# A change to a kernel

A Trainium2 kernel in Tile. Each change is traced through the code before it is run; then its result is given, and at the end why.

## The inputs

From the reference program:

~~~python
D_MODEL = 1024
BATCH = 1
SEQ = 2048
DEPTH = 1
MEM_LEN = 256
HEAD_DIM = 64
CHUNK = 128
A_GROUPS = 4
A_WIDTH = D_MODEL // 2
A_GROUP_W = A_WIDTH // A_GROUPS
SWA_HEADS = 4
SWA_KV_HEADS = 2
SWA_WIDTH = SWA_HEADS * HEAD_DIM
SWA_KV_WIDTH = SWA_KV_HEADS * HEAD_DIM
WINDOW = 128
MEM_HEADS = 4
MEM_WIDTH = MEM_HEADS * HEAD_DIM
MIX_WIDTH = A_WIDTH + SWA_WIDTH + MEM_WIDTH
IN_WIDTH = 2 * A_WIDTH + SWA_WIDTH + 2 * SWA_KV_WIDTH + MEM_WIDTH + MIX_WIDTH
N_BUCKETS = 32
MAX_DISTANCE = 128
EPS = 1e-6
NEG = -1e30
kernel_name = "hymba_gmlp_swa_sink_memxattn_layer"
_drawn_inputs = setup_inputs
def setup_inputs(seed: int = 0) -> dict:
    key = jax.random.key(seed)
    ks = jax.random.split(key, 16)
    f32 = jnp.float32
    x = jax.random.normal(ks[0], (BATCH, SEQ, D_MODEL), f32)
    mem = jax.random.normal(ks[1], (BATCH, MEM_LEN, D_MODEL), f32)
    pre_norm_g = 1.0 + 0.05 * jax.random.normal(ks[2], (DEPTH, D_MODEL), f32)
    post_norm_g = 1.0 + 0.05 * jax.random.normal(ks[3], (DEPTH, D_MODEL), f32)
    mem_norm_g = 1.0 + 0.05 * jax.random.normal(ks[4], (DEPTH, D_MODEL), f32)
    w_in = jax.random.normal(ks[5], (DEPTH, D_MODEL, IN_WIDTH), f32) * D_MODEL ** -0.5
    w_mem_kv = jax.random.normal(ks[6], (DEPTH, D_MODEL, 2 * MEM_WIDTH), f32) * D_MODEL ** -0.5
    v_norm_g = 1.0 + 0.05 * jax.random.normal(ks[7], (DEPTH, A_WIDTH), f32)
    v_norm_b = 0.02 * jax.random.normal(ks[8], (DEPTH, A_WIDTH), f32)
    w_spatial = jax.random.normal(ks[9], (DEPTH, A_GROUPS, CHUNK, CHUNK), f32) * CHUNK ** -0.5
    b_spatial = 1.0 + 0.1 * jax.random.normal(ks[10], (DEPTH, A_GROUPS, CHUNK), f32)
    attn_sinks = 0.5 * jax.random.normal(ks[11], (DEPTH, SWA_HEADS), f32)
    rel_bias = 0.5 * jax.random.normal(ks[12], (N_BUCKETS, SWA_HEADS), f32)
    w_out = jax.random.normal(ks[13], (DEPTH, MIX_WIDTH, D_MODEL), f32) * MIX_WIDTH ** -0.5
    return {"x": x, "mem": mem, "pre_norm_g": pre_norm_g, "post_norm_g": post_norm_g,
            "mem_norm_g": mem_norm_g, "w_in": w_in, "w_mem_kv": w_mem_kv,
            "v_norm_g": v_norm_g, "v_norm_b": v_norm_b, "w_spatial": w_spatial,
            "b_spatial": b_spatial, "attn_sinks": attn_sinks, "rel_bias": rel_bias,
            "w_out": w_out}
def setup_inputs(seed=0):
    import zlib
    import numpy as np
    out = dict(_drawn_inputs(seed))
    spreads = {}
    factors = {'mem_norm_g': 8.0,
     'v_norm_g': 16.544,
     'v_norm_b': 42.891,
     'attn_sinks': 64.0,
     'b_spatial': 5.411,
     'rel_bias': 8.0}
    for name, (base, spread) in spreads.items():
        noise = np.random.default_rng([zlib.crc32(name.encode()), seed]).standard_normal(out[name].shape)
        drawn = base * np.exp(spread * noise) if base else spread * noise
        out[name] = __import__('jax').numpy.asarray(drawn.astype(out[name].dtype))
    for name, factor in factors.items():
        out[name] = (out[name] * factor).astype(out[name].dtype)
    return out
~~~

## The kernel

This version passes the check below.

~~~python
import math
from contextlib import ExitStack
import concourse.bass as bass
import concourse.tile as tile
from concourse import mybir
from concourse.masks import make_identity
from concourse._compat import with_exitstack
F32 = mybir.dt.float32
F32R = mybir.dt.float32r
AF = mybir.ActivationFunctionType
ALU = mybir.AluOpType
AX = mybir.AxisListType
P = 128
D = 1024
KC = D // P
SEQ = 2048
TS = 512
NT = SEQ // TS
MEM = 256
EPS = 1e-6
NEG = -1e30
GELU_A = 0.044715
GELU_C = math.sqrt(2.0 / math.pi)
SCRATCH = 1024
SCALE = 64 ** -0.5
U_V, U_SV, U_K, U_Q, U_MQ, U_Z, U_U, U_O, U_MK, U_MV = 0, 4, 5, 6, 8, 10, 18, 22, 30, 32
N_UNITS = 34
@with_exitstack
def kernel_body(
    ctx: ExitStack,
    tc: tile.TileContext,
    x: bass.AP,
    xT: bass.AP,
    mem: bass.AP,
    memT: bass.AP,
    wst: bass.AP,
    cols: bass.AP,
    gpost: bass.AP,
    vnb: bass.AP,
    wspT: bass.AP,
    bsp: bass.AP,
    sinks: bass.AP,
    rel: bass.AP,
    hot: bass.AP,
    out: bass.AP,
):
    nc = tc.nc
    PSUM = bass.MemoryType.PSUM
    cp = ctx.enter_context(tc.tile_pool(name="cp", bufs=1))
    wp = ctx.enter_context(tc.tile_pool(name="wp", bufs=3))
    sp = ctx.enter_context(tc.tile_pool(name="sp", bufs=2))
    ps_mm = ctx.enter_context(tc.tile_pool(name="ps_mm", bufs=4, space=PSUM))
    ps_l = ctx.enter_context(tc.tile_pool(name="ps_l", bufs=2, space=PSUM))
    ps_t = ctx.enter_context(tc.tile_pool(name="ps_t", bufs=2, space=PSUM))
    dram = ctx.enter_context(tc.tile_pool(name="dram", bufs=1, space=bass.MemoryType.DRAM))
    def f32(ap):
        return ap.bitcast(F32)
    def split(hi, lo, src, lo_engine=None):
        nc.scalar.copy(hi, src)
        (lo_engine or nc.vector).tensor_tensor(lo, src, f32(hi), ALU.subtract)
    order = []
    for t in range(NT):
        order += [(U_V + j, t) for j in range(4)] + [(U_SV, t), (U_K, t), (U_Q, t), (U_Q + 1, t)]
        if t == 0:
            order += [(U_MK, t), (U_MK + 1, t), (U_MV, t), (U_MV + 1, t)]
        order += [(U_MQ, t), (U_MQ + 1, t), (U_Z + 4, t), (U_Z + 5, t), (U_U, t), (U_Z, t), (U_U + 1, t),
                  (U_Z + 1, t), (U_Z + 6, t), (U_Z + 7, t), (U_U + 2, t), (U_Z + 2, t), (U_U + 3, t), (U_Z + 3, t)]
        order += [(U_O + j, t) for j in range(8)]
    ready = {}
    def load_unit(i):
        u, t = order[i]
        raw = wp.tile([P, D], F32, tag="wraw", name=f"wraw_{t}_{u}")
        nc.sync.dma_start(raw, wst[u])
        w = wp.tile([P, 2, D], F32R, tag="whl", name=f"whl_{t}_{u}")
        split(w[:, 0, :], w[:, 1, :], raw, nc.vector if i % 3 == 2 else nc.gpsimd)
        ready[u, t] = w
    def weight_unit(u, t):
        i = order.index((u, t))
        while len(loaded) < min(i + 3, len(order)):
            load_unit(len(loaded))
            loaded.append(1)
        return ready.pop((u, t))
    loaded = []
    def rms_rstd(ss, n, eps, name):
        c = ss.shape[-1]
        a = sp.tile([P, c], F32, tag=f"rs_a{c}", name=f"rsa_{name}")
        nc.vector.tensor_scalar(a, ss, 1.0 / n, eps, ALU.mult, ALU.add)
        r = sp.tile([P, c], F32, tag=f"rs_r{c}", name=f"rsr_{name}")
        nc.gpsimd.tensor_tensor(r, a, mhalf[:, :c], ALU.pow)
        return r
    ident = cp.tile([P, P], F32, name="ident")
    make_identity(nc, ident)
    mhalf = cp.tile([P, 4], F32, name="mhalf")
    nc.vector.memset(mhalf, -0.5)
    colt = cp.tile([P, 20], F32, name="colt")
    nc.sync.dma_start(colt, cols)
    g_pre, g_mem = colt[:, 0:8], colt[:, 8:16]
    hT = cp.tile([P, 2, KC, TS], F32R, name="hT")
    def prep_h(t):
        ss = sp.tile([P, 4], F32, tag="ss", name=f"ss_{t}")
        for i in range(4):
            xs = sp.tile([P, D], F32, tag="xs", name=f"xs_{t}_{i}", bufs=2)
            r0 = t * TS + i * P
            nc.sync.dma_start(xs, x[r0 : r0 + P, :])
            nc.scalar.activation(xs, xs, AF.Square, accum_out=ss[:, i : i + 1])
        rstd = rms_rstd(ss, D, EPS, f"x{t}")
        bc = ps_t.tile([P, TS], F32, tag="t", name=f"bc_{t}")
        for i in range(4):
            nc.tensor.matmul(bc[:, i * P : (i + 1) * P], rstd[:, i : i + 1].broadcast_to([P, P]),
                             ident, start=True, stop=True)
        bcs = sp.tile([P, TS], F32, tag="bcs", name=f"bcs_{t}", bufs=1)
        nc.vector.tensor_copy(bcs, bc)
        for k in range(KC):
            xk = sp.tile([P, TS], F32, tag="xk", name=f"xk_{t}_{k}", bufs=3)
            nc.sync.dma_start(xk, xT[t, k])
            nc.vector.scalar_tensor_tensor(xk, xk, g_pre[:, k : k + 1], bcs, ALU.mult, ALU.mult)
            split(hT[:, 0, k, :], hT[:, 1, k, :], xk)
    def group(w, tag):
        ps = ps_mm.tile([P, TS], F32, tag="mm", name=f"g_{tag}")
        n = 0
        for k in range(KC):
            for wi, hi in ((0, 0), (0, 1), (1, 0)):
                nc.tensor.matmul(ps, w[:, wi, k * P : (k + 1) * P], hT[:, hi, k, :],
                                 start=(n == 0), stop=(n == 3 * KC - 1))
                n += 1
        return ps
    prep_h(0)
    gpost_bc = cp.tile([P, D], F32, name="gpost_bc")
    vnb_bc = sp.tile([P, 512], F32, tag="e", name="vnb_bc", bufs=3)
    wsp = cp.tile([P, 4, P], F32, name="wsp")
    bsp_t = sp.tile([1, 512], F32, tag="e", name="bsp_t", bufs=3)
    sink_bc = cp.tile([P, 4], F32, name="sink_bc")
    nsink = cp.tile([P, 4], F32, name="nsink")
    rel_t = cp.tile([33, 4], F32, name="rel_t")
    hot_t = sp.tile([33, 383], F32, tag="a", name="hot_t", bufs=2)
    ones = cp.tile([1, P], F32, name="ones")
    addend = cp.tile([P, 4, P], F32, name="addend")
    g_v = cp.tile([P, 4], F32, name="g_v")
    bias = cp.tile([P, 4, 256], F32, name="bias")
    vec_d = dram.tile([4, P, 383], F32, name="vec_d")
    def load_constants():
        nc.sync.dma_start(wsp, wspT)
        nc.sync.dma_start(bsp_t, bsp)
        nc.sync.dma_start(rel_t, rel)
        nc.sync.dma_start(hot_t, hot)
        nc.sync.dma_start(vnb_bc, vnb.broadcast_to([P, 512]))
        nc.sync.dma_start(sink_bc, sinks.broadcast_to([P, 4]))
        nc.sync.dma_start(gpost_bc, gpost.broadcast_to([P, D]))
        nc.vector.memset(ones, 1.0)
        nc.vector.tensor_scalar(nsink, sink_bc, -1.0, None, ALU.mult)
        nc.vector.tensor_scalar(g_v, colt[:, 16:20], 0.25, None, ALU.mult)
        nc.gpsimd.affine_select(wsp, wsp, [[0, 4], [1, P]], ALU.is_ge, 0.0, base=0, channel_multiplier=-1)
        ad = ps_t.tile([P, 4, P], F32, tag="t", name="ad")
        for g in range(4):
            nc.tensor.matmul(ad[:, g, :], vnb_bc[:, g * P : (g + 1) * P], wsp[:, g, :], start=True, stop=False)
            nc.tensor.matmul(ad[:, g, :], ones, bsp_t[:, g * P : (g + 1) * P], start=False, stop=True)
        nc.vector.tensor_scalar(addend, ad, 0.25, None, ALU.mult)
        for h in range(4):
            bv = ps_t.tile([P, 383], F32, tag="t", name=f"bv_{h}")
            nc.tensor.matmul(bv, rel_t[:, h : h + 1].broadcast_to([33, P]), hot_t, start=True, stop=True)
            bvs = sp.tile([P, 383], F32, tag="e", name=f"bvs_{h}", bufs=3)
            nc.scalar.copy(bvs, bv)
            nc.sync.dma_start(vec_d[h], bvs)
        for h in range(4):
            flat = vec_d[h].rearrange("q i -> (q i)")
            skew = flat[127 : 127 + 127 * 382 + 383 - 127]
            src = bass.AP(tensor=skew.tensor, offset=skew.offset, ap=[[382, P], [1, 256]])
            nc.sync.dma_start(bias[:, h, :], src)
    MK = cp.tile([P, 4, 2, MEM], F32R, name="MK")
    MV = cp.tile([P, 2, 4, 2, 64], F32R, name="MV")
    def prep_memory():
        ssm = sp.tile([P, 2], F32, tag="ssm", name="ssm", bufs=1)
        for i in range(2):
            ms = sp.tile([P, D], F32, tag="xs", name=f"ms_{i}", bufs=2)
            nc.sync.dma_start(ms, mem[i * P : (i + 1) * P, :])
            nc.scalar.activation(ms, ms, AF.Square, accum_out=ssm[:, i : i + 1])
        rstd = rms_rstd(ssm, D, EPS, "mem")
        bc = ps_t.tile([P, MEM], F32, tag="t", name="bc_mem")
        for i in range(2):
            nc.tensor.matmul(bc[:, i * P : (i + 1) * P], rstd[:, i : i + 1].broadcast_to([P, P]),
                             ident, start=True, stop=True)
        bcs = sp.tile([P, MEM], F32, tag="bcs", name="bcs_mem", bufs=1)
        nc.vector.tensor_copy(bcs, bc)
        mT = sp.tile([P, 2, KC, MEM], F32R, tag="y", name="mT", bufs=1)
        for k in range(KC):
            mk_ = sp.tile([P, MEM], F32, tag="xk", name=f"mk_{k}", bufs=3)
            nc.sync.dma_start(mk_, memT[:, k, :])
            nc.vector.scalar_tensor_tensor(mk_, mk_, g_mem[:, k : k + 1], bcs, ALU.mult, ALU.mult)
            split(mT[:, 0, k, :], mT[:, 1, k, :], mk_)
        for u in range(4):
            w = weight_unit((U_MK if u < 2 else U_MV) + u % 2, 0)
            ps = ps_mm.tile([P, MEM], F32, tag="mm", name=f"gm_{u}")
            n = 0
            for k in range(KC):
                for wi, hi in ((0, 0), (0, 1), (1, 0)):
                    nc.tensor.matmul(ps, w[:, wi, k * P : (k + 1) * P], mT[:, hi, k, :],
                                     start=(n == 0), stop=(n == 3 * KC - 1))
                    n += 1
            if u < 2:
                for e in range(2):
                    h = 2 * u + e
                    src = ps[64 * e : 64 * e + 64, :]
                    for half in (0, 64):
                        split(MK[half : half + 64, h, 0, :], MK[half : half + 64, h, 1, :], src)
            else:
                mvs = sp.tile([P, MEM], F32, tag="e", name=f"mvs_{u}", bufs=3)
                nc.scalar.copy(mvs, ps)
                tp = ps_t.tile([P, 2, 2, 64], F32, tag="t", name=f"mvt_{u}")
                for i in range(2):
                    nc.tensor.transpose(tp[:, i].rearrange("p a b -> p (a b)"),
                                        mvs[:, i * P : (i + 1) * P], ident)
                hs = slice(2 * (u - 2), 2 * (u - 2) + 2)
                split(MV[:, :, hs, 0, :], MV[:, :, hs, 1, :], tp)
    KK = cp.tile([P, 2, 2, P + TS], F32R, name="KK")
    SV = cp.tile([P, 5, 2, 2, 64], F32R, name="SV")
    def split_heads(ps, tag, shape_tag):
        S = sp.tile([P, 2, TS], F32R, tag=shape_tag, name=f"S_{tag}", bufs=1)
        for e in range(2):
            split(S[0:64, e, :], S[64:128, e, :], ps[64 * e : 64 * e + 64, :])
        return S
    def split_heads_fix(ps, tag, shape_tag):
        S = sp.tile([P, 2, TS], F32R, tag=shape_tag, name=f"S_{tag}", bufs=1)
        for e in range(2):
            src = ps[64 * e : 64 * e + 64, :]
            nc.scalar.copy(S[0:64, e, :], src)
            nc.vector.tensor_tensor(S[64:128, e, :], src, f32(S[0:64, e, :]), ALU.subtract)
        return S
    def softmax_values(p, r, vals, tag):
        for e in range(2):
            nc.vector.tensor_scalar(p[:, e, :], p[:, e, :], r[:, e : e + 1], 0.5, ALU.mult, ALU.mult)
        tp = ps_t.tile([P, 2, 256], F32, tag="t", name=f"tp_{tag}")
        js = [j for j in range(2) if vals[j] is not None]
        for j in js:
            for e in range(2):
                nc.tensor.transpose(tp[:, j, e * P : (e + 1) * P], p[:, e, j * P : (j + 1) * P], ident)
        pT = sp.tile([P, 2, 2, 256], F32R, tag="pT", name=f"pT_{tag}")
        a, b = js[0], js[-1] + 1
        split(pT[:, 0, a:b, :], pT[:, 1, a:b, :], tp[:, a:b, :])
        o = ps_t.tile([P, 256], F32, tag="t", name=f"o_{tag}")
        n = 0
        for j in js:
            for s in range(2):
                nc.tensor.matmul(o, vals[j], pT[:, s, j, :], start=(n == 0), stop=(n == 2 * len(js) - 1))
                n += 1
        oh = sp.tile([64, 256], F32, tag="oh", name=f"oh_{tag}")
        nc.scalar.copy(oh, o[64:128, :])
        return o, oh
    def window_attention(t, c, S, O):
        nm = sp.tile([P, 4], F32, tag="nm", name=f"nm_{t}_{c}")
        den = sp.tile([P, 4], F32, tag="den", name=f"den_{t}_{c}")
        es = sp.tile([P, 4], F32, tag="es", name=f"es_{t}_{c}")
        first = t == 0 and c == 0
        Ls = []
        for kv in range(2):
            lg = ps_l.tile([P, 2, 256], F32, tag="l", name=f"l_{t}_{c}_{kv}")
            for e in range(2):
                for s in range(2):
                    nc.tensor.matmul(lg[:, e, :], S[kv][:, e, c * P : (c + 1) * P],
                                     KK[:, kv, s, c * P : c * P + 256], start=(s == 0), stop=(s == 1))
            L = sp.tile([P, 2, 256], F32, tag="L", name=f"L_{t}_{c}_{kv}", bufs=4)
            lo = P if first else 0
            if first:
                nc.gpsimd.memset(L[:, :, 0:P], NEG)
            nc.vector.scalar_tensor_tensor(L[:, :, lo:], lg[:, :, lo:], SCALE,
                                           bias[:, 2 * kv : 2 * kv + 2, lo:], ALU.mult, ALU.add)
            nc.vector.tensor_reduce(nm[:, 2 * kv : 2 * kv + 2], L, axis=AX.X, op=ALU.max, negate=True)
            Ls.append(L)
        nc.vector.tensor_tensor(nm, nm, nsink, ALU.min)
        nc.vector.tensor_tensor(es, sink_bc, nm, ALU.add)
        nc.scalar.activation(es, es, AF.Exp)
        for h in range(4):
            L = Ls[h // 2][:, h % 2, :]
            nc.scalar.activation(L, L, AF.Exp, bias=nm[:, h : h + 1], accum_out=den[:, h : h + 1])
        nc.vector.tensor_tensor(den, den, es, ALU.add)
        nc.vector.reciprocal(den, den)
        for kv in range(2):
            vals = [None if (first and j == 0) else SV[:, c + j, kv].rearrange("p a b -> p (a b)")
                    for j in range(2)]
            o, oh = softmax_values(Ls[kv], den[:, 2 * kv : 2 * kv + 2], vals, f"b{t}_{c}_{kv}")
            for e in range(2):
                nc.vector.tensor_tensor(O[kv][64 * e : 64 * e + 64, c * P : (c + 1) * P],
                                        o[0:64, e * P : (e + 1) * P], oh[:, e * P : (e + 1) * P], ALU.add)
    def memory_attention(t, h, S, O):
        for cc in range(2):
            lg = ps_l.tile([P, 2, 256], F32, tag="l", name=f"ml_{t}_{h}_{cc}")
            nm = sp.tile([P, 2], F32, tag="mnm", name=f"mnm_{t}_{h}_{cc}")
            den = sp.tile([P, 2], F32, tag="mden", name=f"mden_{t}_{h}_{cc}")
            for e in range(2):
                q0 = (2 * cc + e) * P
                for s in range(2):
                    nc.tensor.matmul(lg[:, e, :], S[:, h % 2, q0 : q0 + P], MK[:, h, s, :],
                                     start=(s == 0), stop=(s == 1))
            nc.vector.tensor_reduce(nm, lg, axis=AX.X, op=ALU.max, negate=True)
            nc.vector.tensor_scalar(nm, nm, SCALE, None, ALU.mult)
            p = sp.tile([P, 2, 256], F32, tag="L", name=f"mp_{t}_{h}_{cc}", bufs=4)
            for e in range(2):
                nc.scalar.activation(p[:, e, :], lg[:, e, :], AF.Exp, bias=nm[:, e : e + 1], scale=SCALE,
                                     accum_out=den[:, e : e + 1])
            nc.vector.reciprocal(den, den)
            vals = [MV[:, j, h].rearrange("p a b -> p (a b)") for j in range(2)]
            o, oh = softmax_values(p, den, vals, f"c{t}_{h}_{cc}")
            r0 = 64 * (h % 2)
            nc.vector.tensor_tensor(O[r0 : r0 + 64, 2 * cc * P : 2 * (cc + 1) * P], o[0:64, :], oh, ALU.add)
    def gelu2(ps, tag, out_tag, bufs):
        e = sp.tile([P, TS], F32, tag="e", name=f"e_{tag}", bufs=3)
        nc.scalar.activation(e, ps, AF.Square, scale=math.sqrt(GELU_A))
        nc.vector.scalar_tensor_tensor(e, e, 1.0, ps, ALU.add, ALU.mult)
        nc.scalar.activation(e, e, AF.Tanh, scale=GELU_C)
        G = sp.tile([P, TS], F32, tag=out_tag, name=f"G_{tag}", bufs=bufs)
        nc.vector.scalar_tensor_tensor(G, e, 1.0, ps, ALU.add, ALU.mult)
        return G
    def silu2(ps, tag, out_tag, bufs):
        G = sp.tile([P, TS], F32, tag=out_tag, name=f"Z_{tag}", bufs=bufs)
        nc.scalar.activation(G, ps, AF.Tanh, scale=0.5)
        nc.vector.scalar_tensor_tensor(G, G, 1.0, ps, ALU.add, ALU.mult)
        return G
    for t in range(NT):
        vps = [ps_mm.tile([P, TS], F32, tag="mm", name=f"v_{t}_{i}") for i in range(4)]
        for j in range(4):
            w = weight_unit(U_V + j, t)
            for i in range(4):
                for kk in range(2):
                    k = 2 * j + kk
                    for hi, wi in ((0, 0), (0, 1), (1, 0)):
                        nc.tensor.matmul(vps[i], hT[:, hi, k, i * P : (i + 1) * P],
                                         w[:, wi, kk * 512 : (kk + 1) * 512],
                                         start=(j == 0 and kk == 0 and hi + wi == 0),
                                         stop=(j == 3 and kk == 1 and hi == 1))
        if t == 0:
            load_constants()
        vhat = sp.tile([P, 4, 4, P], F32, tag="vhat", name=f"vhat_{t}", bufs=1)
        for i in range(4):
            G = gelu2(vps[i], f"v{t}_{i}", "G", 2)
            st = sp.tile([P, 4, 6], F32, tag="st", name=f"st_{t}_{i}")
            mv = sp.tile([P, 4, 2], F32, tag="mv", name=f"mv_{t}_{i}")
            for g in range(4):
                nc.vector.bn_stats(st[:, g, :], G[:, g * P : (g + 1) * P])
            for g in range(4):
                nc.vector.bn_aggr(mv[:, g, :], st[:, g, :])
            rv = rms_rstd(mv[:, :, 1], 1, 4 * EPS, f"v{t}_{i}")
            for g in range(4):
                nc.vector.tensor_scalar(vhat[:, i, g, :], G[:, g * P : (g + 1) * P], mv[:, g, 0:1],
                                        rv[:, g : g + 1], ALU.subtract, ALU.mult)
        if t == 0:
            zero = sp.tile([P, 256], F32, tag="oh", name="zero")
            nc.vector.memset(zero, 0.0)
            for kv in range(2):
                nc.vector.tensor_copy(KK[:, kv, :, 0:P], zero.rearrange("p (a b) -> p a b", a=2))
        else:
            nc.vector.tensor_copy(KK[:, :, :, 0:P], f32(KK[:, :, :, TS : TS + P]))
            nc.gpsimd.tensor_copy(SV[:, 0], f32(SV[:, 4]))
        ps = group(weight_unit(U_SV, t), f"sv{t}")
        svs = sp.tile([P, TS], F32, tag="e", name=f"svs_{t}", bufs=3)
        nc.scalar.copy(svs, ps)
        tp = ps_t.tile([P, 4, 2, 64], F32, tag="t", name=f"svt_{t}")
        for i in range(4):
            nc.tensor.transpose(tp[:, i].rearrange("p a b -> p (a b)"), svs[:, i * P : (i + 1) * P], ident)
        split(SV[:, 1:5, :, 0, :], SV[:, 1:5, :, 1, :], tp)
        ps = group(weight_unit(U_K, t), f"k{t}")
        for kv in range(2):
            src = ps[64 * kv : 64 * kv + 64, :]
            for half in (0, 64):
                nc.scalar.copy(KK[half : half + 64, kv, 0, P:], src)
                nc.vector.tensor_tensor(KK[half : half + 64, kv, 1, P:], src,
                                        f32(KK[half : half + 64, kv, 0, P:]), ALU.subtract)
        SB = [split_heads_fix(group(weight_unit(U_Q + i, t), f"q{t}_{i}"), f"q{t}_{i}", f"S{i}")
              for i in range(2)]
        if t == 0:
            prep_memory()
        SC = [split_heads_fix(group(weight_unit(U_MQ + i, t), f"mq{t}_{i}"), f"mq{t}_{i}", f"S{2 + i}")
              for i in range(2)]
        OB = [sp.tile([P, TS], F32, tag="O", name=f"OB_{t}_{i}", bufs=2) for i in range(2)]
        y = sp.tile([P, 2, KC, TS], F32R, tag="y", name=f"y_{t}", bufs=1)
        def gate_bc(i):
            ps = group(weight_unit(U_Z + 4 + i, t), f"z{t}_{4 + i}")
            return silu2(ps, f"z{t}_{4 + i}", "ZB", 2)
        def gate_a(g):
            U = gelu2(group(weight_unit(U_U + g, t), f"u{t}_{g}"), f"u{t}_{g}", "G", 2)
            pg = ps_t.tile([P, 4, P], F32, tag="t", name=f"sg_{t}_{g}")
            for i in range(4):
                nc.tensor.matmul(pg[:, i, :], vhat[:, i, g, :], wsp[:, g, :], start=True, stop=True)
            a = sp.tile([P, 4, P], F32, tag="a", name=f"a_{t}_{g}")
            nc.vector.scalar_tensor_tensor(a, pg, g_v[:, g : g + 1],
                                           addend[:, g, None, :].broadcast_to([P, 4, P]), ALU.mult, ALU.add)
            af = a.rearrange("p a b -> p (a b)")
            nc.vector.tensor_tensor(af, af, U, ALU.mult)
            Z = silu2(group(weight_unit(U_Z + g, t), f"z{t}_{g}"), f"z{t}_{g}", "G", 2)
            nc.vector.tensor_tensor(af, af, Z, ALU.mult)
            split(y[:, 0, g, :], y[:, 1, g, :], af)
        def finish(k, O, Z):
            nc.vector.tensor_tensor(O, O, Z, ALU.mult)
            split(y[:, 0, k, :], y[:, 1, k, :], O)
        ZB = []
        for i in range(4):
            window_attention(t, i, SB, OB)
            if i < 2:
                ZB.append(gate_bc(i))
            else:
                gate_a(i - 2)
        for i in range(2):
            finish(4 + i, OB[i], ZB[i])
        OC = [sp.tile([P, TS], F32, tag="O", name=f"OC_{t}_{i}", bufs=2) for i in range(2)]
        for i in range(4):
            memory_attention(t, i, SC[i // 2], OC[i // 2])
            if i < 2:
                ZB.append(gate_bc(2 + i))
            else:
                gate_a(i)
        for i in range(2):
            finish(6 + i, OC[i], ZB[2 + i])
        if t + 1 < NT:
            prep_h(t + 1)
        ssp = sp.tile([P, 2, 4], F32, tag="ssp", name=f"ssp_{t}")
        osb = [sp.tile([P, D], F32, tag=f"S{i}", name=f"osb_{t}_{i}", bufs=1) for i in range(4)]
        for hf in range(2):
            ops = [ps_mm.tile([P, 512], F32, tag="mm", name=f"op_{t}_{hf}_{i}") for i in range(4)]
            for j in range(4):
                w = weight_unit(U_O + 4 * hf + j, t)
                for i in range(4):
                    for kk in range(2):
                        k = 2 * j + kk
                        for hi, wi in ((0, 0), (0, 1), (1, 0)):
                            nc.tensor.matmul(ops[i], y[:, hi, k, i * P : (i + 1) * P],
                                             w[:, wi, kk * 512 : (kk + 1) * 512],
                                             start=(j == 0 and kk == 0 and hi + wi == 0),
                                             stop=(j == 3 and kk == 1 and hi == 1))
            for i in range(4):
                half = osb[i][:, hf * 512 : (hf + 1) * 512]
                junk = sp.tile([P, 512], F32, tag="e", name=f"jk_{t}_{hf}_{i}", bufs=3)
                nc.scalar.activation(junk, ops[i], AF.Square, accum_out=ssp[:, hf, i : i + 1])
                nc.vector.tensor_tensor(half, ops[i], gpost_bc[:, hf * 512 : (hf + 1) * 512], ALU.mult)
        sst = sp.tile([P, 4], F32, tag="sst", name=f"sst_{t}")
        nc.vector.tensor_tensor(sst, ssp[:, 0, :], ssp[:, 1, :], ALU.add)
        rp = rms_rstd(sst, D, EPS, f"o{t}")
        for i in range(4):
            r0 = t * TS + i * P
            xr = sp.tile([P, D], F32, tag="xs", name=f"xr_{t}_{i}", bufs=2)
            nc.sync.dma_start(xr, x[r0 : r0 + P, :])
            nc.vector.scalar_tensor_tensor(xr, osb[i], rp[:, i : i + 1], xr, ALU.mult, ALU.add)
            nc.scalar.dma_start(out[r0 : r0 + P, :], xr)
_ORDER = ["x", "xT", "mem", "memT", "wst", "cols", "gpost", "vnb", "wspT", "bsp", "sinks", "rel", "hot"]
def _bucket_pattern():
    import numpy as np
    n_buckets, max_distance, window = 32, 128, 128
    dist = 255 - np.arange(383)
    n = np.maximum(dist, 0)
    exact = n_buckets // 2
    large = exact + (np.log(np.maximum(n, 1) / exact) / np.log(max_distance / exact)
                     * (n_buckets - exact)).astype(np.int32)
    bucket = np.where(n < exact, n, np.minimum(large, n_buckets - 1))
    valid = (dist >= 0) & (dist < window)
    hot = np.zeros((n_buckets + 1, 383), np.float32)
    hot[bucket[valid], np.nonzero(valid)[0]] = 1.0
    hot[n_buckets, ~valid] = NEG
    return hot
def kernel(**inputs):
    import numpy as np
    import concourse.bacc as bacc
    from concourse.bass_utils import run_bass_kernel_spmd
    a = {k: np.asarray(v) for k, v in inputs.items()}
    x = a["x"][0]
    mem = a["mem"][0]
    w_in, w_mem, w_out = a["w_in"][0], a["w_mem_kv"][0], a["w_out"][0]
    def by_rows(w):
        return w.reshape(KC, P, w.shape[1]).transpose(1, 0, 2)
    def channels(w, c0):
        return by_rows(w[:, c0 : c0 + P]).reshape(P, D)
    def row_pairs(w, c0, j):
        return by_rows(w[:, c0 : c0 + 512])[:, 2 * j : 2 * j + 2].reshape(P, D)
    units = [row_pairs(w_in, 512, j) for j in range(4)]
    units += [channels(w_in, c) for c in (1408, 1280, 1024, 1152, 1536, 1664)]
    units += [channels(w_in, 1792 + P * i) for i in range(8)]
    units += [channels(w_in, P * i) for i in range(4)]
    units += [row_pairs(w_out, 512 * hf, j) for hf in range(2) for j in range(4)]
    units += [channels(w_mem, P * i) for i in range(4)]
    def column(v):
        return v.reshape(-1, P).T
    arrays = {
        "x": x,
        "xT": x.reshape(NT, TS, KC, P).transpose(0, 2, 3, 1),
        "mem": mem,
        "memT": by_rows(mem.T),
        "wst": np.stack(units),
        "cols": np.concatenate([column(a["pre_norm_g"][0]), column(a["mem_norm_g"][0]),
                                column(a["v_norm_g"][0])], axis=1),
        "gpost": a["post_norm_g"],
        "vnb": a["v_norm_b"],
        "wspT": a["w_spatial"][0].transpose(2, 0, 1),
        "bsp": a["b_spatial"].reshape(1, 512),
        "sinks": a["attn_sinks"],
        "rel": np.concatenate([a["rel_bias"], np.ones((1, 4), a["rel_bias"].dtype)]),
        "hot": _bucket_pattern(),
    }
    arrays = {f"in_{k}": np.ascontiguousarray(arrays[k]) for k in _ORDER}
    nc = bacc.Bacc("TRN2", target_bir_lowering=False, num_devices=1, dynamic_dma_scratch_size=SCRATCH)
    args = [nc.dram_tensor(n, v.shape, mybir.dt.from_np(v.dtype), kind="ExternalInput").ap()
            for n, v in arrays.items()]
    args.append(nc.dram_tensor("out", (SEQ, D), F32, kind="ExternalOutput").ap())
    with tile.TileContext(nc) as tc:
        kernel_body(tc, *args)
    r = run_bass_kernel_spmd(nc, [arrays], core_ids=[0])
    return r.results[0]["out"].reshape(1, SEQ, D)
~~~

## The check

Each version is built for the chip and then run in the instruction-level simulator with its race detector on. The run must end, and the outputs must be finite and agree with the reference within bounds. A version can fail by a data race, a semaphore race, a deadlock, NaN or inf, wrong values, a read of memory that it has not written, or a refusal by the build. The simulator fills memory that was never written with NaN and refuses most reads of bytes that still belong to an earlier tile. Tile gives a tile its slot at its first write; tiles of one tag take their slots in the order in which the code first writes them, while other ready work may be reordered; a deadlock over slots is found when the kernel is built.

## Change 1, to the kernel above

~~~diff
--- before.py
+++ after.py
@@ -96,7 +96,7 @@
     nc.sync.dma_start(colt, cols)
     g_pre, g_mem = colt[:, 0:8], colt[:, 8:16]
     hT = cp.tile([P, 2, KC, TS], F32R, name="hT")
-    def prep_h(t):
+    def token_stats(t):
         ss = sp.tile([P, 4], F32, tag="ss", name=f"ss_{t}")
         for i in range(4):
             xs = sp.tile([P, D], F32, tag="xs", name=f"xs_{t}_{i}", bufs=2)
@@ -110,21 +110,29 @@
                              ident, start=True, stop=True)
         bcs = sp.tile([P, TS], F32, tag="bcs", name=f"bcs_{t}", bufs=1)
         nc.vector.tensor_copy(bcs, bc)
-        for k in range(KC):
-            xk = sp.tile([P, TS], F32, tag="xk", name=f"xk_{t}_{k}", bufs=3)
-            nc.sync.dma_start(xk, xT[t, k])
+        return rstd, bcs
+    def load_h(t, k, bcs):
+        xk = sp.tile([P, TS], F32, tag="xk", name=f"xk_{t}_{k}", bufs=2)
+        nc.sync.dma_start(xk, xT[t, k])
+        if bcs is None:
+            nc.vector.tensor_scalar(xk, xk, g_pre[:, k : k + 1], None, ALU.mult)
+        else:
             nc.vector.scalar_tensor_tensor(xk, xk, g_pre[:, k : k + 1], bcs, ALU.mult, ALU.mult)
-            split(hT[:, 0, k, :], hT[:, 1, k, :], xk)
-    def group(w, tag):
-        ps = ps_mm.tile([P, TS], F32, tag="mm", name=f"g_{tag}")
+        split(hT[:, 0, k, :], hT[:, 1, k, :], xk)
+    late = {}
+    def group(w, t, tag, pool=None):
+        ps = (pool or ps_mm).tile([P, TS], F32, tag="l" if pool else "mm", name=f"g_{tag}")
         n = 0
         for k in range(KC):
             for wi, hi in ((0, 0), (0, 1), (1, 0)):
                 nc.tensor.matmul(ps, w[:, wi, k * P : (k + 1) * P], hT[:, hi, k, :],
                                  start=(n == 0), stop=(n == 3 * KC - 1))
                 n += 1
+        if t == 0:
+            sc = sp.tile([P, TS], F32, tag="a", name=f"sc_{tag}", bufs=3)
+            nc.vector.tensor_tensor(sc, ps, late["bcs"], ALU.mult)
+            return sc
         return ps
-    prep_h(0)
     gpost_bc = cp.tile([P, D], F32, name="gpost_bc")
     vnb_bc = sp.tile([P, 512], F32, tag="e", name="vnb_bc", bufs=3)
     wsp = cp.tile([P, 4, P], F32, name="wsp")
@@ -132,7 +140,7 @@
     sink_bc = cp.tile([P, 4], F32, name="sink_bc")
     nsink = cp.tile([P, 4], F32, name="nsink")
     rel_t = cp.tile([33, 4], F32, name="rel_t")
-    hot_t = sp.tile([33, 383], F32, tag="a", name="hot_t", bufs=2)
+    hot_t = sp.tile([33, 383], F32, tag="a", name="hot_t", bufs=3)
     ones = cp.tile([1, P], F32, name="ones")
     addend = cp.tile([P, 4, P], F32, name="addend")
     g_v = cp.tile([P, 4], F32, name="g_v")
@@ -183,7 +191,7 @@
         nc.vector.tensor_copy(bcs, bc)
         mT = sp.tile([P, 2, KC, MEM], F32R, tag="y", name="mT", bufs=1)
         for k in range(KC):
-            mk_ = sp.tile([P, MEM], F32, tag="xk", name=f"mk_{k}", bufs=3)
+            mk_ = sp.tile([P, MEM], F32, tag="xk", name=f"mk_{k}", bufs=2)
             nc.sync.dma_start(mk_, memT[:, k, :])
             nc.vector.scalar_tensor_tensor(mk_, mk_, g_mem[:, k : k + 1], bcs, ALU.mult, ALU.mult)
             split(mT[:, 0, k, :], mT[:, 1, k, :], mk_)
@@ -214,11 +222,6 @@
     KK = cp.tile([P, 2, 2, P + TS], F32R, name="KK")
     SV = cp.tile([P, 5, 2, 2, 64], F32R, name="SV")
     def split_heads(ps, tag, shape_tag):
-        S = sp.tile([P, 2, TS], F32R, tag=shape_tag, name=f"S_{tag}", bufs=1)
-        for e in range(2):
-            split(S[0:64, e, :], S[64:128, e, :], ps[64 * e : 64 * e + 64, :])
-        return S
-    def split_heads_fix(ps, tag, shape_tag):
         S = sp.tile([P, 2, TS], F32R, tag=shape_tag, name=f"S_{tag}", bufs=1)
         for e in range(2):
             src = ps[64 * e : 64 * e + 64, :]
@@ -317,6 +320,9 @@
     for t in range(NT):
         vps = [ps_mm.tile([P, TS], F32, tag="mm", name=f"v_{t}_{i}") for i in range(4)]
         for j in range(4):
+            if t == 0:
+                load_h(t, 2 * j, None)
+                load_h(t, 2 * j + 1, None)
             w = weight_unit(U_V + j, t)
             for i in range(4):
                 for kk in range(2):
@@ -327,10 +333,15 @@
                                          start=(j == 0 and kk == 0 and hi + wi == 0),
                                          stop=(j == 3 and kk == 1 and hi == 1))
         if t == 0:
+            late["rstd"], late["bcs"] = token_stats(t)
             load_constants()
         vhat = sp.tile([P, 4, 4, P], F32, tag="vhat", name=f"vhat_{t}", bufs=1)
         for i in range(4):
-            G = gelu2(vps[i], f"v{t}_{i}", "G", 2)
+            v = vps[i]
+            if t == 0:
+                v = sp.tile([P, TS], F32, tag="a", name=f"sc_v{i}", bufs=3)
+                nc.scalar.activation(v, vps[i], AF.Copy, scale=late["rstd"][:, i : i + 1])
+            G = gelu2(v, f"v{t}_{i}", "G", 2)
             st = sp.tile([P, 4, 6], F32, tag="st", name=f"st_{t}_{i}")
             mv = sp.tile([P, 4, 2], F32, tag="mv", name=f"mv_{t}_{i}")
             for g in range(4):
@@ -349,42 +360,43 @@
         else:
             nc.vector.tensor_copy(KK[:, :, :, 0:P], f32(KK[:, :, :, TS : TS + P]))
             nc.gpsimd.tensor_copy(SV[:, 0], f32(SV[:, 4]))
-        ps = group(weight_unit(U_SV, t), f"sv{t}")
-        svs = sp.tile([P, TS], F32, tag="e", name=f"svs_{t}", bufs=3)
-        nc.scalar.copy(svs, ps)
+        svs = group(weight_unit(U_SV, t), t, f"sv{t}", ps_l)
+        if t > 0:
+            ps, svs = svs, sp.tile([P, TS], F32, tag="e", name=f"svs_{t}", bufs=3)
+            nc.scalar.copy(svs, ps)
         tp = ps_t.tile([P, 4, 2, 64], F32, tag="t", name=f"svt_{t}")
         for i in range(4):
             nc.tensor.transpose(tp[:, i].rearrange("p a b -> p (a b)"), svs[:, i * P : (i + 1) * P], ident)
         split(SV[:, 1:5, :, 0, :], SV[:, 1:5, :, 1, :], tp)
-        ps = group(weight_unit(U_K, t), f"k{t}")
+        ps = group(weight_unit(U_K, t), t, f"k{t}", ps_l)
         for kv in range(2):
             src = ps[64 * kv : 64 * kv + 64, :]
             for half in (0, 64):
                 nc.scalar.copy(KK[half : half + 64, kv, 0, P:], src)
                 nc.vector.tensor_tensor(KK[half : half + 64, kv, 1, P:], src,
                                         f32(KK[half : half + 64, kv, 0, P:]), ALU.subtract)
-        SB = [split_heads_fix(group(weight_unit(U_Q + i, t), f"q{t}_{i}"), f"q{t}_{i}", f"S{i}")
+        SB = [split_heads(group(weight_unit(U_Q + i, t), t, f"q{t}_{i}"), f"q{t}_{i}", f"S{i}")
               for i in range(2)]
         if t == 0:
             prep_memory()
-        SC = [split_heads_fix(group(weight_unit(U_MQ + i, t), f"mq{t}_{i}"), f"mq{t}_{i}", f"S{2 + i}")
+        SC = [split_heads(group(weight_unit(U_MQ + i, t), t, f"mq{t}_{i}"), f"mq{t}_{i}", f"S{2 + i}")
               for i in range(2)]
         OB = [sp.tile([P, TS], F32, tag="O", name=f"OB_{t}_{i}", bufs=2) for i in range(2)]
         y = sp.tile([P, 2, KC, TS], F32R, tag="y", name=f"y_{t}", bufs=1)
         def gate_bc(i):
-            ps = group(weight_unit(U_Z + 4 + i, t), f"z{t}_{4 + i}")
+            ps = group(weight_unit(U_Z + 4 + i, t), t, f"z{t}_{4 + i}")
             return silu2(ps, f"z{t}_{4 + i}", "ZB", 2)
         def gate_a(g):
-            U = gelu2(group(weight_unit(U_U + g, t), f"u{t}_{g}"), f"u{t}_{g}", "G", 2)
+            U = gelu2(group(weight_unit(U_U + g, t), t, f"u{t}_{g}"), f"u{t}_{g}", "G", 2)
             pg = ps_t.tile([P, 4, P], F32, tag="t", name=f"sg_{t}_{g}")
             for i in range(4):
                 nc.tensor.matmul(pg[:, i, :], vhat[:, i, g, :], wsp[:, g, :], start=True, stop=True)
-            a = sp.tile([P, 4, P], F32, tag="a", name=f"a_{t}_{g}")
+            a = sp.tile([P, 4, P], F32, tag="a", name=f"a_{t}_{g}", bufs=3)
             nc.vector.scalar_tensor_tensor(a, pg, g_v[:, g : g + 1],
                                            addend[:, g, None, :].broadcast_to([P, 4, P]), ALU.mult, ALU.add)
             af = a.rearrange("p a b -> p (a b)")
             nc.vector.tensor_tensor(af, af, U, ALU.mult)
-            Z = silu2(group(weight_unit(U_Z + g, t), f"z{t}_{g}"), f"z{t}_{g}", "G", 2)
+            Z = silu2(group(weight_unit(U_Z + g, t), t, f"z{t}_{g}"), f"z{t}_{g}", "G", 2)
             nc.vector.tensor_tensor(af, af, Z, ALU.mult)
             split(y[:, 0, g, :], y[:, 1, g, :], af)
         def finish(k, O, Z):
@@ -409,7 +421,9 @@
         for i in range(2):
             finish(6 + i, OC[i], ZB[2 + i])
         if t + 1 < NT:
-            prep_h(t + 1)
+            _, bcs = token_stats(t + 1)
+            for k in range(KC):
+                load_h(t + 1, k, bcs)
         ssp = sp.tile([P, 2, 4], F32, tag="ssp", name=f"ssp_{t}")
         osb = [sp.tile([P, D], F32, tag=f"S{i}", name=f"osb_{t}_{i}", bufs=1) for i in range(4)]
         for hf in range(2):
@@ -430,14 +444,21 @@
                 nc.scalar.activation(junk, ops[i], AF.Square, accum_out=ssp[:, hf, i : i + 1])
                 nc.vector.tensor_tensor(half, ops[i], gpost_bc[:, hf * 512 : (hf + 1) * 512], ALU.mult)
         sst = sp.tile([P, 4], F32, tag="sst", name=f"sst_{t}")
-        nc.vector.tensor_tensor(sst, ssp[:, 0, :], ssp[:, 1, :], ALU.add)
-        rp = rms_rstd(sst, D, EPS, f"o{t}")
-        for i in range(4):
+        last = t == NT - 1
+        for i in range(4):
+            xr = sp.tile([P, D], F32, tag="xs", name=f"xr_{t}_{i}", bufs=2)
             r0 = t * TS + i * P
-            xr = sp.tile([P, D], F32, tag="xs", name=f"xr_{t}_{i}", bufs=2)
             nc.sync.dma_start(xr, x[r0 : r0 + P, :])
-            nc.vector.scalar_tensor_tensor(xr, osb[i], rp[:, i : i + 1], xr, ALU.mult, ALU.add)
-            nc.scalar.dma_start(out[r0 : r0 + P, :], xr)
+            if last:
+                nc.vector.tensor_tensor(sst[:, i : i + 1], ssp[:, 0, i : i + 1], ssp[:, 1, i : i + 1], ALU.add)
+                rp = rms_rstd(sst[:, i : i + 1], D, EPS, f"o{t}_{i}")
+            elif i == 0:
+                nc.vector.tensor_tensor(sst, ssp[:, 0, :], ssp[:, 1, :], ALU.add)
+                rp4 = rms_rstd(sst, D, EPS, f"o{t}")
+            r = rp if last else rp4[:, i : i + 1]
+            for c in (slice(0, 512), slice(512, D)) if last else (slice(0, D),):
+                nc.vector.scalar_tensor_tensor(xr[:, c], osb[i][:, c], r, xr[:, c], ALU.mult, ALU.add)
+                nc.scalar.dma_start(out[r0 : r0 + P, c], xr[:, c])
 _ORDER = ["x", "xT", "mem", "memT", "wst", "cols", "gpost", "vnb", "wspT", "bsp", "sinks", "rel", "hot"]
 def _bucket_pattern():
     import numpy as np
~~~

### Trace

1. Hunks in the diff's order.
 - `prep_h` becomes `token_stats` (tags ss, xs, bcs; PSUM tag t) and returns `rstd, bcs`.
 - `load_h` is new: tag xk, now bufs=2, writes hT slice k. With `bcs is None` it applies only g_pre.
 - `group` gains `t` and `pool`. With a pool it uses tag l. At t=0 it multiplies by `late["bcs"]` into tag a and returns that SBUF tile.
 - The early `prep_h(0)` goes; tag a goes from 2 to 3 bufs; mk_ uses 2 xk bufs.
 - `split_heads_fix` is folded into `split_heads`.
 - Token loop, t=0: hT is loaded in pairs inside the V loop, then stats, then constants. vps[i] is scaled by `late["rstd"]` into tag a.
 - SV and K groups move to ps_l; SV skips the svs copy at t=0.
 - Later tiles: `token_stats(t+1)` followed by eight `load_h`.
 - The tail is split by row block when last, with c=1 calls of `rms_rstd` (tags rs_a1, rs_r1).

2. Space. Resident cp tiles total about 73,984 B with small ones padded to 32 B. wp is 3*(4096+8192)=36,864 B. The large sp tags before the change: xs 8192, bcs 2048, xk 6144, e 6144, a 4096, y 32768, S0..S3 16384, pT 8192, oh 2048, L 8192, vhat 8192, G 4096, ZB 4096, O 4096, which is 114,688 B. Small sp tags add about 1056 B. The total is 226,592 B of about 228,200 B, which is 229,376 less the 1024 of scratch, roughly. The change gives -2048 (xk), +2048 (a) and about +128 (rs_a1, rs_r1), hence 226,720 B. It fits. PSUM stays at 4+2+2 = 8 banks, and a [128,512] fp32 tile in tag l is one bank.

3. Arithmetic of the delayed norm. Is the row scale applied once everywhere at t=0? vps[i] is tokens by channels, so `scale=late["rstd"][:, i : i + 1]` is right per partition. Group outputs are channels by tokens, and bcs holds rstd along the free axis, so `nc.vector.tensor_tensor(sc, ps, late["bcs"], ALU.mult)` is right. For t>0, hT receives bcs in `load_h`. The values agree.

4. hT order at t=0: trip j=0 writes k=0,1 and its matmuls read k=0,1; j=3 writes 6,7 and reads 6,7. The first full read is the SV group, after all eight. Nothing unwritten is read.

5. Lifetime of `late["rstd"]`, tag rs_r4, 2 slots. It is read through sc_v3, while rv of v0, v1 and so on use the same tag. Could rv_v1 stall on rstd for ever? sc_v3 needs one of three a slots; sc_v0's is free once gelu2 of v0 has read it, which needs no rv. So sc_v3 can run and release rstd. That closes.

6. Tag a, 3 slots. hot_t is read by four bv matmuls that depend on nothing later. In gate_a, sc_u dies after gelu2, then `a` and sc_z are live: two at once. S tiles are filled from sc_q and release it. No cycle there.

7. bcs_0 is made in `token_stats(0)` by `bcs = sp.tile([P, TS], F32, tag="bcs", name=f"bcs_{t}", bufs=1)`. Its readers are all t=0 groups: sv, k, q0, q1, mq0, mq1, z4, z5, u0, z0, and on to z3. Before the change its last reader was the k=7 multiply of `prep_h(0)`.

8. Who else writes tag bcs during that span? `prep_memory()` is called after SB and before SC, and holds `bcs = sp.tile([P, MEM], F32, tag="bcs", name="bcs_mem", bufs=1)`. There is one slot. bcs_mem's first write, `nc.vector.tensor_copy(bcs, bc)`, must wait until bcs_0 is released, and the release depends on every accessor of bcs_0, including sc_mq0 through sc_z3.

9. Can those later readers run before bcs_mem? sc_mq0 reads the mq0 group's PSUM tile in tag mm. In code order the mm tiles are v0..v3, q0, q1, gm_0..gm_3, then mq0. gm_0's first write is a matmul reading `mT[:, hi, k, :]`, and mT is written from mk_, which is multiplied by bcs_mem. Tiles of one tag are first written in code order, so mq0 cannot get its mm slot before gm_0 is written. The cycle is: bcs_mem waits for bcs_0's release; the release waits for sc_mq0; sc_mq0 waits for g_mq0; g_mq0 comes behind gm_0; gm_0 waits for mT; mT waits for bcs_mem.

10. Could reordering escape it? The weights give a second form. `whl` has 3 slots, the MK and MV units precede MQ in `order`, and MK0 is held until gm_0's matmuls have run. MK0, MK1 and MV0 fill the slots, so MV1 and MQ0 wait. No schedule avoids it, and no other slot exists under tag bcs.

11. Quadrants. At t=0 `src` is now SBUF. In `split_heads` with e=1, in0 starts at partition 64 while `f32(S[0:64, e, :])` starts at 0; KK has the same with kv=0, half=64 and with kv=1, half=0. The Trainium skill's Vector engine page says the compiler back end refuses a `tensor_tensor` whose SBUF inputs start on different partitions (NCC_IBIR297). Tile itself orders such instructions rather than refusing them, outside `tile_critical` and staggered loops. A back-end refusal would come after scheduling, so this is a second fault, met later if at all.

12. Tail. When last, `sst[:, i : i + 1]` and the c=1 `rms_rstd` use `mhalf[:, :1]`, and `rp` is read within its own trip. For other t, `rp4` is made at i=0 and read at i=0..3. The two halves write disjoint xr and out columns. Sound.

13. Weighing: the tag bcs cycle holds on every schedule and is met while slots are allocated in the build. The quadrant mismatch in step 11 ranks behind it. The forecast is that the build finds a deadlock over the single bcs slot between bcs_0 and bcs_mem.

Verdict before the run: it deadlocks (chance of passing: 3 in 100).

### Result

The version deadlocked.

~~~text
DeadlockException: Deadlock detected!
Tile mk_2_630 (needed by I-631, InstDMACopy from kernel.py::195) is waiting for a slot of tag 'xk' of pool 'sp' (bufs=2); all of that tag's slots are held by mk_0_620, mk_1_625.
Tile whl_0_33_700 (needed by I-701, InstTensorCopy from kernel.py::59) is waiting for a slot of tag 'whl' of pool 'wp' (bufs=3); all of that tag's slots are held by whl_0_30_531, whl_0_31_568, whl_0_32_662.
Tile xr_0_2_2230 (needed by I-2231, InstDMACopy from kernel.py::451) is waiting for a slot of tag 'xs' of pool 'sp' (bufs=2); all of that tag's slots are held by xr_0_0_2217, xr_0_1_2226.
Tile wraw_0_14_810 (needed by I-811, InstDMACopy from kernel.py::73) is waiting for a slot of tag 'wraw' of pool 'wp' (bufs=3); all of that tag's slots are held by wraw_0_33_698, wraw_0_8_736, wraw_0_9_773.
Tile bcs_mem_617 (needed by I-618, InstTensorCopy from kernel.py::191) is waiting for a slot of tag 'bcs' of pool 'sp' (bufs=1); all of that tag's slots are held by bcs_0_294.
Tile l_0_3_0_1236 (needed by I-1237, InstMatmult from kernel.py::261) is waiting for a slot of tag 'l' of pool 'ps_l' (bufs=2); all of that tag's slots are held by l_0_2_0_1086, l_0_2_1_1094.
Tile L_0_2_0_1091 (needed by I-1092, InstTensorScalarPtr from kernel.py::267) is waiting for a slot of tag 'L' of pool 'sp' (bufs=4); all of that tag's slots are held by L_0_0_0_895, L_0_0_1_904, L_0_1_0_990, L_0_1_1_998.
If the tiles on a line above must be live at the same time, raise bufs= for their tag or give some of them another tag.
  line 520, in kernel: with tile.TileContext(nc) as tc:
~~~

## Trying a fix

Steps 8 and 9 found it: bcs_mem_617 waits for the only bcs slot, held by bcs_0_294; mk_2_630 and the full whl ring follow. bcs_mem needs another slot: tag oh has 1024 B ones. Step 11's mixed-quadrant subtractions are mended too, by scaling in PSUM.

~~~diff
--- before.py
+++ after.py
@@ -130,7 +130,5 @@
                 n += 1
         if t == 0:
-            sc = sp.tile([P, TS], F32, tag="a", name=f"sc_{tag}", bufs=3)
-            nc.vector.tensor_tensor(sc, ps, late["bcs"], ALU.mult)
-            return sc
+            nc.vector.tensor_tensor(ps, ps, late["bcs"], ALU.mult)
         return ps
     gpost_bc = cp.tile([P, D], F32, name="gpost_bc")
@@ -188,5 +186,5 @@
             nc.tensor.matmul(bc[:, i * P : (i + 1) * P], rstd[:, i : i + 1].broadcast_to([P, P]),
                              ident, start=True, stop=True)
-        bcs = sp.tile([P, MEM], F32, tag="bcs", name="bcs_mem", bufs=1)
+        bcs = sp.tile([P, MEM], F32, tag="oh", name="bcs_mem")
         nc.vector.tensor_copy(bcs, bc)
         mT = sp.tile([P, 2, KC, MEM], F32R, tag="y", name="mT", bufs=1)
@@ -361,8 +359,7 @@
             nc.vector.tensor_copy(KK[:, :, :, 0:P], f32(KK[:, :, :, TS : TS + P]))
             nc.gpsimd.tensor_copy(SV[:, 0], f32(SV[:, 4]))
-        svs = group(weight_unit(U_SV, t), t, f"sv{t}", ps_l)
-        if t > 0:
-            ps, svs = svs, sp.tile([P, TS], F32, tag="e", name=f"svs_{t}", bufs=3)
-            nc.scalar.copy(svs, ps)
+        ps = group(weight_unit(U_SV, t), t, f"sv{t}", ps_l)
+        svs = sp.tile([P, TS], F32, tag="e", name=f"svs_{t}", bufs=3)
+        nc.scalar.copy(svs, ps)
         tp = ps_t.tile([P, 4, 2, 64], F32, tag="t", name=f"svt_{t}")
         for i in range(4):
~~~

In tag oh, bcs_mem follows only zero and precedes every attention oh tile, so neither of its neighbours needs bcs_0 released. Its 1024 B match zero's, so no space is added. Scaling in place keeps each later subtraction to one SBUF input and one PSUM input; the SV copy is restored because the transposes need SBUF. The remaining risk is a further slot cycle or a refusal of the in-place PSUM multiply, and both look small. Chance of passing: 87 in 100.

The patched version passed the check.

The pass confirms that the waits ended with the new slot. It leaves the step 11 edit unproven alone, and the patched version was not run on a chip. The patch cures the deadlock. Scaling in PSUM gives up the early release of the t=0 group tiles and the skipped SV copy. "each later subtraction" is too wide: `split(y[:, 0, g, :], y[:, 1, g, :], af)` has two SBUF inputs. A second bcs slot would break the same wait, but its 2,048 B exceed the roughly 1,500 B that step 2's counts leave, so another tag would have to give up space.

## Why change 1 failed

The rule comes from the stated behaviour of Tile and from the message: a slot is freed only after all accessors of its tile, and tiles of one tag are first written in code order. Before the change the last reader of the first bcs tile was the k=7 multiply in `prep_h(0)`, so the slot could be freed before `prep_memory()` wrote its own.

On a chip. The build stops while the instructions are being ordered, so no program exists and nothing reaches a chip.

The trace in hindsight. Steps 7 to 9 decided it: the longer life of bcs_0, the single slot, and the order of the mm tiles. Step 10's count also holds: MK0, MK1 and MV0 are whl_0_30, whl_0_31 and whl_0_32, with whl_0_33 waiting. The byte sums of step 2 recount to 226,592 and 226,720.

The runs shown here do not settle step 11's doubt. The failing build stopped in scheduling, and the patched version no longer has those mixed-start SBUF inputs.

To carry over. When a change delays the use of a tile in a one-slot tag, list every tile of that tag first written before the new last reader, and check whether that reader depends on one of them, through slot order of another tag included.
